# A change to a kernel

A Trainium2 kernel in raw Bass. Each change is traced through the code before it is run; then its result is given, and at the end why.

## The inputs

From the reference program:

~~~python
D_MODEL = 1024
BATCH = 1
SEQ = 256
DEPTH = 1
DEC_BATCH = 8
DEC_SEQ = 8
PAST_LEN = 2048
PAGE_SIZE = 128
MIX_WIDTH = D_MODEL
POOL_WIDTH = MIX_WIDTH // 2
GMLP_WIDTH = MIX_WIDTH - POOL_WIDTH
POOL_WINDOWS = (2, 4, 8, 16)
N_POOL_GROUPS = len(POOL_WINDOWS)
POOL_GROUP = POOL_WIDTH // N_POOL_GROUPS
POOL_HIST = max(POOL_WINDOWS) - 1
CHUNK = 128
N_GMLP_HEADS = 4
GMLP_HEAD = GMLP_WIDTH // N_GMLP_HEADS
IN_WIDTH = POOL_WIDTH + 2 * GMLP_WIDTH
N_EXPERT_GROUPS = 4
EXPERTS_PER_GROUP = 8
N_EXPERTS = N_EXPERT_GROUPS * EXPERTS_PER_GROUP
TOP_K_INNER = 2
D_EXPERT = D_MODEL // 2
PLE_DIM = 256
EPS = 1e-6
kernel_name = 'hybrid_pool_gmlp_hmoe_decode_step'
_drawn_inputs = setup_inputs
def setup_inputs(seed: int = 0) -> dict:
    key = jax.random.key(seed)
    ks = jax.random.split(key, 32)
    f = jnp.float32
    nrm = lambda k, shape, s: jax.random.normal(k, shape, f) * s
    gain = lambda k, shape: 1.0 + 0.05 * jax.random.normal(k, shape, f)
    return {
        'x_prompt': nrm(ks[0], (BATCH, SEQ, D_MODEL), 1.0),
        'x_sample': nrm(ks[1], (DEC_BATCH, DEC_SEQ, D_MODEL), 1.0),
        'state_pool': nrm(ks[2], (DEPTH, DEC_BATCH, POOL_HIST, POOL_WIDTH), 0.5),
        'p_prompt': nrm(ks[3], (DEPTH, BATCH, SEQ, PLE_DIM), 1.0),
        'p_sample': nrm(ks[4], (DEPTH, DEC_BATCH, DEC_SEQ, PLE_DIM), 1.0),
        'g_mix': gain(ks[5], (DEPTH, D_MODEL)),
        'w_in': nrm(ks[6], (DEPTH, D_MODEL, IN_WIDTH), D_MODEL ** -0.5),
        'w_pool': nrm(ks[7], (DEPTH, N_POOL_GROUPS, POOL_GROUP, POOL_GROUP), POOL_GROUP ** -0.5),
        'pool_scale': gain(ks[8], (DEPTH, POOL_WIDTH)),
        'g_v': gain(ks[9], (DEPTH, GMLP_WIDTH)),
        'b_v': nrm(ks[10], (DEPTH, GMLP_WIDTH), 0.02),
        'w_spatial': nrm(ks[11], (DEPTH, N_GMLP_HEADS, CHUNK, CHUNK), CHUNK ** -0.5),
        'b_spatial': gain(ks[12], (DEPTH, N_GMLP_HEADS, CHUNK)),
        'w_out': nrm(ks[13], (DEPTH, MIX_WIDTH, D_MODEL), MIX_WIDTH ** -0.5),
        'g_ffn': gain(ks[14], (DEPTH, D_MODEL)),
        'w_rg': nrm(ks[15], (DEPTH, D_MODEL, N_EXPERT_GROUPS), D_MODEL ** -0.5),
        'b_rg': nrm(ks[16], (DEPTH, N_EXPERT_GROUPS), 0.01),
        'w_re': nrm(ks[17], (DEPTH, D_MODEL, N_EXPERTS), D_MODEL ** -0.5),
        'b_re': nrm(ks[18], (DEPTH, N_EXPERTS), 0.01),
        'w_eg': nrm(ks[19], (DEPTH, N_EXPERTS, D_MODEL, D_EXPERT), D_MODEL ** -0.5),
        'w_eu': nrm(ks[20], (DEPTH, N_EXPERTS, D_MODEL, D_EXPERT), D_MODEL ** -0.5),
        'w_ed': nrm(ks[21], (DEPTH, N_EXPERTS, D_EXPERT, D_MODEL), D_EXPERT ** -0.5),
        'w_ple': nrm(ks[22], (DEPTH, PLE_DIM, D_MODEL), PLE_DIM ** -0.5),
        'g_ple': gain(ks[23], (DEPTH, D_MODEL)),
        'w_ple_gate': nrm(ks[24], (DEPTH, D_MODEL, D_MODEL), D_MODEL ** -0.5),
        'g_final': gain(ks[25], (D_MODEL,)),
    }
def setup_inputs(seed=0):
    import zlib
    import numpy as np
    out = dict(_drawn_inputs(seed))
    spreads = {}
    factors = {'b_v': 2.726, 'b_rg': 4.766, 'b_re': 5.126, 'g_ple': 7.73}
    for name, (base, spread) in spreads.items():
        noise = np.random.default_rng([zlib.crc32(name.encode()), seed]).standard_normal(out[name].shape)
        drawn = base * np.exp(spread * noise) if base else spread * noise
        out[name] = __import__('jax').numpy.asarray(drawn.astype(out[name].dtype))
    for name, factor in factors.items():
        out[name] = (out[name] * factor).astype(out[name].dtype)
    return out
~~~

## The kernel

This version passes the check below. Parts that the changes do not touch are left out, as marked.

~~~python
from contextlib import ExitStack
import numpy as np
import concourse.bass as bass
from concourse import mybir
from concourse.alu_op_type import AluOpType as ALU
ACT = mybir.ActivationFunctionType
AX = mybir.AxisListType
F32 = mybir.dt.float32
F32R = mybir.dt.float32r
BF16 = mybir.dt.bfloat16
I32 = mybir.dt.int32
U32 = mybir.dt.uint32
P = 128
D = 1024
KC = D // P
SEQ, DEC_B, DEC_L = 256, 8, 8
NS = DEC_B * DEC_L
NT = SEQ + NS
TILES = 3
ROWS = [P, P, NS]
W = 512
NG = 4
# ... lines 23 to 25 left out
EXT = EXT_S + DEC_B * EXT_B
# ... lines 27 to 31 left out
PASSES = -(-NT // SLOTS)
HALF = 64
PAIRS = NE // 2
RING = 6
BLOCK = 512
MBLOCKS = 8
UBLOCKS = 4
SBLOCKS = 3
SPLIT = SBLOCKS * BLOCK
UNITS = 12
# ... lines 42 to 45 left out
def need(eng, sem, value):
    if not (isinstance(value, int) and value <= 0):
        eng.wait_ge(sem, value)
def chain(eng, sem):
    count = [0]
    def link(ins):
        count[0] += 1
        ins.then_inc(sem, 1)
        eng.wait_ge(sem, count[0])
    return link
def build(nc, x_prompt, x_sample, state_pool, p_prompt, p_sample, g_mix, w_in, w_pool, pool_scale,
# ... lines 57 to 60 left out
    with ctx:
        ctx.enter_context(nc.allow_non_contiguous_dma(reason="small transposed weights"))
        def sem(name):
            return ctx.enter_context(nc.semaphore(name))
        hn_rows = nc.dram_tensor("hn_rows", (NT, D), F32, kind="Internal").ap()
        moe_rows = nc.dram_tensor("moe_rows", (2 * NT, D), F32, kind="Internal").ap()
# ... lines 67 to 71 left out
        w_in_v = w_in[0].rearrange("(p k) n -> p k n", k=KC)
        w_out_v = w_out[0].rearrange("(k p) n -> p k n", p=P)
        w_gate_v = w_ple_gate[0].rearrange("(p k) n -> p (k n)", k=KC)
        def sb(name, shape, dt=F32, stack=ctx):
            return stack.enter_context(nc.sbuf_tensor(name, shape, dt))
        ring = sb("ring", [P, RING, MBLOCKS * BLOCK])
        h = sb("h", [P, TILES, D])
        ple = sb("ple", [P, TILES, D])
        w_ple_sb = sb("w_ple_sb", [P, 2, D])
        xg = sb("xg", [2 * SLOTS, D])
# ... lines 82 to 93 left out
        with ExitStack() as mixer:
            def sa(name, shape, dt=F32):
                return sb(name, shape, dt, mixer)
            perm = sa("perm", [P, TILES, KC, P])
            nT = sa("nT", [P, KC, TILES * P])
            mixT = sa("mixT", [P, KC, NT])
            vt = sa("vt", [P, TILES, W])
            g_row = sa("g_row", [P, D])
            wsT = sa("wsT", [P, NG, P])
            rt = sa("rt", [P, KC, NG + NE])
            cols = sa("cols", [P, 4 + 4 * 16 + 16 + 6 * TILES + 2 * TILES])
            rows = sa("rows", [1, P + NG * P + NG * NS])
# ... lines 106 to 110 left out
        with ExitStack() as experts:
            hi = sb("hi", [P, HI_RING, SPLIT], F32R, experts)
            lo = sb("lo", [P, LO_RING, SPLIT], F32R, experts)
            xr = sb("xr", [P, KC, 2, 2, HALF], F32R, experts)
# ... lines 115 to 119 left out
            yc = sb("yc", [SLOTS, D], F32, experts)
            yo = sb("yo", [SLOTS, D], F32, experts)
        p_tok = mixT[:, 0:3, 0:PLE]
        pT = ple[:, 2, D - 2 * TILES * P:D].rearrange("p (k t) -> p k t", k=2)
        small_w = ring[:, 5, 0:2 * D]
        gv_row, bv_row = ring[:, 5, 2 * D:2 * D + W], ring[:, 5, 2 * D + W:3 * D]
        wsp = small_w[:, 0:W].rearrange("p (h s) -> p h s", h=NG)
        hist = small_w[0:DEC_B * HIST, W:2 * W]
        wpl = small_w[:, 2 * W:3 * W].rearrange("p (g d) -> p g d", g=NG)
        bd_raw, bd = (small_w[0:NS, a:a + NG * NS].rearrange("p (h t) -> p h t", h=NG)
                      for a in (3 * W, 3 * W + NG * NS))
# ... lines 131 to 137 left out
        bss = rows[0:1, P + NG * P:P + NG * (P + NS)]
        lgT = mixT[:, :, :].rearrange("p a b -> p (a b)")[0:NG + NE, 0:TILES * P]
        hp_out = perm[0:HIST, 0].rearrange("p a b -> p (a b)")[:, 0:W]
        a_new = perm[:, 0, NG:KC, 0:NS]
        hs_out = perm[0:NS, 1].rearrange("p a b -> p (a b)")[:, 0:W]
        junk = win[:, :, :, :].rearrange("p a g n -> p (a g n)")[:, 0:TILES * D].rearrange(
            "p (t d) -> p t d", t=TILES)
        zp = ext[:, :, HIST:EXT_S]
        zs = ext[:, :, EXT_S:EXT].rearrange("p g (b n) -> p g b n", b=DEC_B)
# ... lines 147 to 171 left out
        s_g, m_1, m_t, e_2 = (take_t(1) for _ in range(4))
        pen = take_t(NG)
        taken[0] += taken[0] % 2
        before, ones_b = low_ones[:, 0, :], low_ones[:, 1, :]
        tok_f = cols[:, 68:68 + 2 * TILES].rearrange("p (t c) -> p t c", t=TILES)
        ps = ctx.enter_context(nc.psum_tensor("ps", [P, 8, 512], F32))
# ... lines 178 to 183 stand in the diff
        gvb_in, bd_in = sem("gvb_in"), sem("bd_in")
        ple_in, last_in = sem("w_ple_in"), sem("last_half_in")
        raw_in = [sem(f"raw_in{s}") for s in range(RING)]
        ident_s, const_s, pool_c = sem("ident_ready"), sem("consts_ready"), sem("pool_chain")
        ws_masked, bd_ready = sem("ws_masked"), sem("bd_ready")
        vec_c, pass_c = sem("vector_chain"), sem("pass_chain")
        sq, ms, rt_s = sem("squares_summed"), sem("mean_squares"), sem("roots")
        normed, nT_s, nT_f = sem("rows_normed"), sem("normed_transposed"), sem("transposes_copied")
        pT_s, pT_f, ple_s, ple_f = sem("p_transposed"), sem("pT_copied"), sem("ple_done"), sem("ple_copied")
        ht_s, set_s, hist_f, wsp_f = sem("hist_in_transposed"), sem("setup_transposed"), sem("hist_copied"), sem("wsT_copied")
        a_s, a_f, v_s, v_f, u_s, u_f = (sem(n) for n in (
            "a_done", "a_copied", "v_done", "v_gelu", "u_done", "u_gelu"))
        v_ms, v_rt, v_n, v_out = sem("v_variance"), sem("v_root"), sem("v_normed"), sem("v_stored")
        hst_s, hst_f, hst_out = sem("hist_transposed"), sem("hist_rows_copied"), sem("hist_stored")
        pooled, pl_s, pl_f = sem("pooled"), sem("pool_mixed"), sem("pool_scaled")
        sp_s, sp_f, wo_s, h_s = sem("spatial_done"), sem("gated"), sem("w_out_done"), sem("h_ready")
# ... lines 200 to 207 left out
        turns = sem("pool_turns")
        pass_done, scattered, experts_done = sem("pass_done"), sem("all_scattered"), sem("experts_done")
        hi_ready, lo_ready, unit_done = sem("hi_ready"), sem("lo_ready"), sem("unit_done")
        gu_copied, t_done, silu_done, h_step, hr_ready = (sem(n) for n in (
            "gate_up_copied", "gate_up_transposed", "silu_done", "hidden_step", "hidden_ready"))
        y_copied, y_added, y_scat = sem("y_copied"), sem("y_added"), sem("y_scattered")
# ... lines 214 to 220 stand in the diff
        tr2, cp2, gt_s, sig_s, h3_s, y_s, out_s = (sem(n) for n in (
            "transposed2", "copied2", "gate_done", "sigmoid_done", "h_final", "y_ready", "y_stored"))
        block = ctx.enter_context(nc.Block())
        def over_pass(eng, one_pass):
            one_pass(0)
            eng.wait_ge(most_r, 1)
            busiest = eng.value_load(most[0:1, 0:1], min_val=0, max_val=NT)
            with eng.If(busiest > SLOTS):
                with eng.Fori(1, PASSES) as q:
                    with eng.If(busiest > q * SLOTS):
                        one_pass(q)
            return busiest
        def over_rounds(eng, q, step):
            step(q * ROUNDS, 0, q, True, False)
            with eng.Fori(1, PAIRS) as i:
                step(q * ROUNDS + i, i, q, False, False)
            step(q * ROUNDS + PAIRS, PAIRS, q, False, True)
        def has(u, first, last):
            down_b = u // 2 == 2
            return down_b if last else not (first and down_b)
        def counted(u, first, last):
            return {(True, False, 3): 3, (False, True, 4): 5, (False, True, 5): 7}.get((first, last, u), 1)
        def wait_for_buffer(eng, n, u, last, size):
            if last:
                eng.wait_ge(unit_done, n * UNITS + u - 3 - size)
            elif not (isinstance(n, int) and n * UNITS + u < size):
                eng.wait_ge(unit_done, n * UNITS + u - size + 1)
        @block.sync
        def _(sp):
            for t, r in enumerate(ROWS):
                sp.dma_start(h[0:r, t, :], x_rows[t]).then_inc(x_in[t], 16)
                if t == 0:
                    sp.dma_start(g_row[:, :], g_mix.partition_broadcast(P).rearrange(
                        "q o d -> q (o d)")).then_inc(g_row_in, 16)
            for slot, part in enumerate((0, 2, 1)):
                sp.dma_start(ring[:, slot, :].rearrange("p (k n) -> p k n", k=KC),
                             w_in_v[:, :, part * W:(part + 1) * W]).then_inc(raw_in[slot], 16)
                if slot == 0:
# ... lines 259 to 261 left out
                    sp.dma_start(wsp, w_spatial[0].rearrange("h t s -> t h s")).then_inc(setup_in, 16)
            for s in range(2):
                sp.dma_start(ring[:, 3 + s, :].rearrange("p (k n) -> p k n", k=4),
# ... lines 265 to 269 left out
            expert_w = [w_eg[0].rearrange("e (p k) n -> e p (k n)", k=KC),
                        w_eu[0].rearrange("e (p k) n -> e p (k n)", k=KC),
                        w_ed[0].rearrange("e (p j) n -> e p (j n)", j=4)]
            def load_round(n, i, q, first, last):
                for slot in range(RING):
                    if has(2 * slot, first, last):
                        sp.wait_ge(wo_s, 3)
                        sp.wait_ge(unit_done, (n - 1) * UNITS + 2 * slot + 2)
                        kind, of_b = ((0, 0), (1, 0), (2, -1), (0, 1), (1, 1), (2, 0))[slot]
                        src = expert_w[kind][bass.ds(i * 2 + of_b, 1), :, :].rearrange("o p n -> (o p) n")
                        if last:
                            cut = UBLOCKS * BLOCK
                            sp.dma_start(ring[:, slot, 0:cut], src[:, 0:cut]).then_inc(raw_in[slot], 16)
                            sp.dma_start(ring[:, slot, cut:], src[:, cut:]).then_inc(last_in, 16)
                        else:
                            sp.dma_start(ring[:, slot, :], src).then_inc(raw_in[slot], 16)
            def store_mixer():
                sp.wait_ge(hst_f, 2)
# ... lines 288 to 293 left out
                sp.dma_start(new_vchunk[0].rearrange("b l w -> (b l) w"), vt[0:NS, 2, :]).then_inc(v_out, 16)
            def store_hn():
                for t, r in enumerate(ROWS):
                    sp.wait_ge(normed, 3 + t + 1)
                    sp.dma_start(hn_rows[t * P:t * P + r, :],
                                 perm[0:r, t].rearrange("p k q -> p (k q)")).then_inc(hn_out, 16)
            def first_round(n, i, q, first, last):
                for slot, tenant, count, kind, e in ((0, a_s, NG, 0, 0), (1, v_s, TILES, 1, 0),
                                                     (5, pl_s, NG, 2, 0), (3, wo_s, TILES, 0, 1),
                                                     (4, wo_s, TILES, 1, 1)):
                    sp.wait_ge(tenant, count)
                    sp.dma_start(ring[:, slot, :], expert_w[kind][e]).then_inc(raw_in[slot], 16)
                    if slot == 1:
                        store_mixer()
                store_hn()
            def one_pass(q):
                def step(n, i, q, first, last):
                    (first_round if isinstance(n, int) and n == 0 else load_round)(n, i, q, first, last)
# ... lines 312 to 316 left out
            for s in range(2):
                sp.wait_ge(unit_done, UNITS * (PAIRS - 1) + 2 * (3 + s) + 2)
                sp.dma_start(ring[:, 3 + s, :], w_gate_v[:, 4 * D * s:4 * D * (s + 1)]).then_inc(gate_in, 16)
            sp.wait_ge(unit_done, UNITS * PAIRS)
            for c, g in enumerate((g_ple, g_final.rearrange("(o d) -> o d", o=1))):
                sp.dma_start(ring[:, 5, c * D:(c + 1) * D], g.partition_broadcast(P).rearrange(
                    "q o d -> q (o d)")).then_inc(gl_in, 16)
            sp.wait_ge(y_scat, 16 * NE)
# ... lines 325 to 331 stand in the diff
            sp.wait_ge(out_s, 16 * TILES)
            sp.wait_ge(hst_out, 32)
            sp.wait_ge(hist_kept, 16)
            sp.wait_ge(v_out, 16)
        @block.gpsimd
        def _(pool):
# ... lines 338 to 341 left out
            link(nc.gpsimd.memset(bd_raw, 0.0))
            for b in range(DEC_B):
                pool.dma_start(bd_raw[DEC_L * b:DEC_L * (b + 1), :, DEC_L * b:DEC_L * (b + 1)],
                               w_spatial[0].rearrange("h t s -> t h s")[0:DEC_L, :, 0:DEC_L]).then_inc(bd_in, 16)
# ... lines 346 to 358 left out
            pool.wait_ge(wsp_f, 2)
            nc.gpsimd.affine_select(out=bd, in_=bd, compare_op=ALU.is_ge, fill=0.0, base=0,
                                    pattern=[[0, NG], [1, NS]], channel_multiplier=-1).then_inc(bd_ready, 1)
            pool.wait_ge(row_in_s, 16)
            nc.gpsimd.tensor_copy(
                bss.rearrange("p (h b l) -> p h b l", h=NG, b=DEC_B),
                bsp[:, :, 0:DEC_L].unsqueeze(2).to_broadcast([1, NG, DEC_B, DEC_L])).then_inc(bd_ready, 1)
# ... lines 366 to 368 left out
            pool.wait_ge(pooled, NG + 1)
# ... lines 370 to 376 left out
            nc.gpsimd.affine_select(out=before, in_=ones_b, compare_op=ALU.is_gt, fill=0.0, base=0,
# ... lines 378 to 381 left out
            def gather(x, i):
# ... lines 383 to 388 left out
                for e in range(2):
                    nc.gpsimd.indirect_dma_start(
                        xg[e * SLOTS:(e + 1) * SLOTS, :], None, hn_rows,
                        bass.IndirectOffsetOnAxis(cur[:, e:e + 1].bitcast(U32), 0),
                        bounds_check=NT - 1, oob_is_err=False).then_inc(x_gath, 16)
            def scatter(x, i):
# ... lines 395 to 400 left out
                nc.gpsimd.indirect_dma_start(
                    moe_rows, bass.IndirectOffsetOnAxis(cur[:, 2:3].bitcast(U32), 0), yo[:, :], None,
                    bounds_check=2 * NT - 1, oob_is_err=False).then_inc(y_scat, 16)
            def step(n, i, q, first, last):
                if first:
# ... lines 406 to 409 left out
                if not first:
# ... lines 411 to 437 left out
        def _(pe):
            mm = nc.tensor.matmul
            def tr(out, in_):
                k = in_.shape[0]
                return nc.tensor.transpose(out, in_, ident[0:k, 0:k])
            pe.wait_ge(ident_s, 1)
            def transposes(t, r, bank, m):
                for k in range(KC):
                    last = tr(ps[:, bank + k // 4, (k % 4) * P:(k % 4) * P + m], perm[0:m, t, k, :])
                return last
            for t, r in enumerate(ROWS):
# ... lines 449 to 451 left out
                transposes(t, r, 4 + 2 * (t % 2), r).then_inc(nT_s, 1)
            w_a, w_v, w_u = (ring[:, s, :].rearrange("p (k n) -> p k n", k=KC) for s in range(3))
            pe.wait_ge(nT_f, 3)
            pe.wait_ge(raw_in[0], 16)
            for g in range(NG):
                for k in range(KC):
                    last = mm(ps[:, 4 + g, 0:NT], w_a[:, k, g * P:(g + 1) * P], nT[:, k, 0:NT],
                              start=k == 0, stop=k == KC - 1)
                last.then_inc(a_s, 1)
            pe.wait_ge(p_in, 16 * TILES)
            for t, r in enumerate(ROWS):
                for k in range(2):
                    n = 2 * t + k
                    last = tr(ps[:, n // 4, (n % 4) * P:(n % 4) * P + r],
                              p_tok[0:r, t, :].rearrange("p (q k) -> p k q", k=2)[:, k, :])
            last.then_inc(pT_s, 1)
            pe.wait_ge(setup_in, 32)
            for g in range(NG):
# ... lines 470 to 476 stand in the diff
            pe.wait_ge(hist_f, 1)
            for t, r in enumerate(ROWS):
                for k in range(KC):
                    last = mm(ps[0:r, t, :], nT[:, k, t * P:t * P + r], w_v[:, k, :],
                              start=k == 0, stop=k == KC - 1)
                last.then_inc(v_s, 1)
            pe.wait_ge(raw_in[2], 16)
            pe.wait_ge(wsp_f, 1)
            for g in range(NG):
                if g:
                    pe.wait_ge(a_f, g)
                for k in range(KC):
# ... lines 489 to 506 stand in the diff
            pe.wait_ge(const_s, 3)
            pe.wait_ge(row_in_s, 16)
            pe.wait_ge(u_f, 1)
            for g in range(NG):
                for c in range(2):
                    out = ps[:, g // 2, (g % 2) * SEQ + c * P:(g % 2) * SEQ + (c + 1) * P]
                    mm(out, vt[:, c, g * P:(g + 1) * P], wsT[:, g, :], start=True, stop=False)
                    mm(out, ones, bsp[:, g, :], start=False, stop=True)
                out = ps[:, 3, g * NS:(g + 1) * NS]
# ... lines 516 to 542 stand in the diff
                    last = mm(ps[0:NG + NE, LOGITS, t * P:t * P + r], rt[:, k, :], nT[:, k, t * P:t * P + r],
                              start=k == 0, stop=k == KC - 1)
                last.then_inc(lgT_s, 1)
            w_out_product(0, P)
            w_out_product(1, P)
            turn_hn(0, P)
            w_out_product(2, NS)
# ... lines 550 to 553 left out
            turn_hn(2, NS)
            logits(2, NS)
            pe.wait_ge(lgT_f, 1)
            for t in range(TILES):
                last = tr(ps[:, LOGIT_ROWS, t * (NG + NE):(t + 1) * (NG + NE)], lgT[:, t * P:(t + 1) * P])
            last.then_inc(lg_s, 1)
            def ple_product(n):
                t, half = n // 2, n % 2
# ... lines 562 to 565 left out
                for k in range(2):
                    done = mm(ps[0:ROWS[t], ple_bank[n], :], pT[:, k, t * P:t * P + ROWS[t]],
                              w_ple_sb[:, k, half * BLOCK:(half + 1) * BLOCK], start=k == 0, stop=k == 1)
# ... lines 569 to 572 left out
            for t in range(TILES):
                for c in range(t + 1):
                    mm(ps[:, PLACES, t * NE:(t + 1) * NE], before if c == t else ones_b, memb[:, c, :],
                       start=c == 0, stop=c == t)
            for c in range(TILES):
                last = mm(ps[:, PLACES, TILES * NE:(TILES + 1) * NE], ones_b, memb[:, c, :],
                          start=c == 0, stop=c == TILES - 1)
            last.then_inc(pos_s, 1)
            def pick_slots(q, n):
                bank, experts_n = ((FIRST_IDX, 2), (IDX, NE))[n]
                pe.wait_ge(sel_r, 2 * q + n + 1)
                for e in range(experts_n):
                    for t in range(TILES):
                        last = mm(ps[0:SLOTS, bank, 3 * e:3 * e + 3], sel[:, t, :, e], tok[:, t, :],
                                  start=t == 0, stop=t == TILES - 1)
                last.then_inc(idx_s, 1)
            def turn_x(x):
                pe.wait_ge(x_gath, (x + 1) * 32)
                for k in range(KC):
                    last = tr(p_x[:, k // 4, (k % 4) * P:(k % 4) * P + 2 * SLOTS],
                              xg[:, k * P:(k + 1) * P])
                last.then_inc(x_done, 1)
            def multiply(n, u, first, last):
                pe.wait_ge(lo_ready, n * UNITS + u + 1)
                slot, e, down = u // 2, u // 6, u % 6 >= 4
                for b in range(UBLOCKS):
# ... lines 599 to 607 left out
                    cut = slice(b * BLOCK, (b + 1) * BLOCK)
                    if b < SBLOCKS:
                        mm(out, parts, hi[:, u % HI_RING, cut], start=begin, stop=False)
                        done = mm(out, parts, lo[:, u % LO_RING, cut], start=False, stop=end)
                    else:
                        done = mm(out, z, ring[:, slot, blk * BLOCK:(blk + 1) * BLOCK],
                                  start=begin, stop=end)
                done.then_inc(unit_done, counted(u, first, last))
            def turn_hidden(x):
# ... lines 617 to 620 left out
                for c in range(2):
                    for j in range(4):
                        done = mm(p_t[:, c, j, :], gu[:, c, j, :], fold[:, :], start=True, stop=True)
                done.then_inc(t_done, 1)
            def step(n, i, q, first, last):
# ... lines 626 to 628 left out
                for u in range(UNITS):
                    if not has(u, first, last):
                        continue
                    if u == 4:
                        pe.wait_ge(hr_ready, x)
                        pe.wait_ge(y_added, x - 1)
                    if u == 10:
                        turn_x(n + 1)
                        pe.wait_ge(hr_ready, x + 1)
                        need(pe, y_added, x)
# ... lines 639 to 645 stand in the diff
            def one_pass(q):
                pick_slots(q, 0)
                if isinstance(q, int):
                    for n in (1, 2, 3):
                        ple_product(n)
                pe.wait_ge(most_r, 1)
# ... lines 652 to 664 left out
            for t, r in enumerate(ROWS):
                pe.wait_ge(cp2, t + 1)
                for half in range(2):
                    for k in range(KC):
                        w = ring[:, 3 + k // 4, (k % 4) * D + half * BLOCK:(k % 4) * D + (half + 1) * BLOCK]
                        last = mm(ps[0:r, 2 * t + half, :], nT[:, k, t * P:t * P + r], w,
                                  start=k == 0, stop=k == KC - 1)
                    last.then_inc(gt_s, 1)
                    if half == 0 and t < TILES - 1:
                        turn_rows(t + 1, ROWS[t + 1])
        @block.scalar
        def _(act):
            acti = nc.scalar.activation
            def norm(t, r, col, s_sq, s_ms, s_rt, base):
                acti(junk[0:r, t, :], h[0:r, t, :], ACT.Square,
                     accum_out=stat[0:r, col, t:t + 1]).then_inc(s_sq, 1)
                act.wait_ge(s_ms, base + t + 1)
                acti(stat[0:r, col + 2, t:t + 1], stat[0:r, col + 1, t:t + 1], ACT.Sqrt).then_inc(s_rt, 1)
# ... lines 683 to 686 left out
            act.dma_start(wpl, w_pool[0].rearrange("g c d -> c g d")).then_inc(wpl_in, 16)
            act.dma_start(bsp, b_spatial).then_inc(row_in_s, 16)
            act.dma_start(b_col[0:NG, :], b_rg.rearrange("o n -> n o")).then_inc(b_in, 16)
            act.dma_start(b_col[NG:NG + NE, :], b_re.rearrange("o n -> n o")).then_inc(b_in, 16)
            act.dma_start(gv_row, g_v.partition_broadcast(P).rearrange("q o d -> q (o d)")).then_inc(gvb_in, 16)
            act.dma_start(bv_row, b_v.partition_broadcast(P).rearrange("q o d -> q (o d)")).then_inc(gvb_in, 16)
            act.dma_start(rt[:, :, 0:NG], w_rg[0].rearrange("(p k) n -> p k n", k=KC)).then_inc(small_in, 16)
            act.dma_start(rt[:, :, NG:NG + NE], w_re[0].rearrange("(p k) n -> p k n", k=KC)).then_inc(small_in, 16)
# ... lines 695 to 700 stand in the diff
            act.wait_ge(v_ms, 3)
            acti(stat[:, 6, :], stat[:, 5, :], ACT.Sqrt).then_inc(v_rt, 1)
            for g in range(NG):
                act.wait_ge(u_s, g + 1)
# ... lines 705 to 712 stand in the diff
                acti(mixT[:, g, :], ps[:, 4 + g, 0:NT], ACT.Copy, scale=psc[:, g:g + 1]).then_inc(pl_f, 1)
            for t, r in enumerate(ROWS):
                act.wait_ge(h_s, t + 1)
                norm(t, r, 8, sq, ms, rt_s, 3)
            act.wait_ge(ex_in, 1)
            acti(grp_w[:, :, :], grp_x[:, :, :], ACT.Exp).then_inc(ge_s, 1)
            act.wait_ge(ex2_in, 1)
            acti(e_2[:, :, :], m_t[:, :, :], ACT.Exp).then_inc(e2_s, 1)
            def copy_ple(n):
                t, half = n // 2, n % 2
                act.wait_ge(ple_s, n + 1)
                acti(ple[0:ROWS[t], t, half * BLOCK:(half + 1) * BLOCK], ps[0:ROWS[t], ple_bank[n], :],
                     ACT.Copy).then_inc(ple_f, 1)
            def high_x(n):
                act.wait_ge(x_done, n + 1)
                for e in range(2):
                    last = acti(xr[:, :, e, 0, 0:SLOTS],
                                p_x.rearrange("p b (k s) -> p (b k) s", s=P)[:, :, e * SLOTS:(e + 1) * SLOTS],
                                ACT.Copy)
                last.then_inc(xhi_done, 1)
            def copy_y(x, units):
                act.wait_ge(unit_done, units)
                need(act, y_added, x)
                acti(yc[:, :].rearrange("p (b n) -> p b n", b=2), p_y[HALF:HALF + SLOTS, :, :],
                     ACT.Copy).then_inc(y_copied, 1)
            def high_w(n, i, q, u, first, last):
# ... lines 739 to 743 left out
                off = (u % 2) * UBLOCKS * BLOCK
                acti(hi[:, u % HI_RING, :], ring[:, u // 2, off:off + SPLIT],
                     ACT.Copy).then_inc(hi_ready, counted(u, first, last))
            def copy_gu(n, x, u):
                c = (u % 6) // 2
                act.wait_ge(unit_done, n * UNITS + u + 1)
                if c == 0:
                    need(act, t_done, x)
                acti(gu[:, c, :, :].rearrange("p j q -> p q j"),
                     p_gu[:, c, :].rearrange("p (q j) -> p q j", j=4), ACT.Copy).then_inc(gu_copied, 1)
            def silu(x):
                act.wait_ge(t_done, x + 1)
                need(act, hr_ready, x)
                acti(sg[:, :, :], p_t[:, 0], ACT.Silu).then_inc(silu_done, 1)
            def step(n, i, q, first, last):
                x = (q * PAIRS + i) * 2
                def high(*units):
                    for u in units:
# ... lines 762 to 767 stand in the diff
                    high(0)
                    copy_ple(0)
                    high(1)
                    for m in (1, 2, 3):
                        copy_ple(m)
# ... lines 773 to 776 left out
                    high(2)
                elif not last:
                    high_x(n)
                    high(0, 1, 2)
                if not first:
                    copy_y(x - 2, (n - 1) * UNITS + 12)
                if not last:
# ... lines 784 to 789 stand in the diff
                    high(6, 7)
                    copy_gu(n, x, 3)
                    high(8, 9)
                if not first:
                    copy_y(x - 1, n * UNITS + 6)
                if not last:
                    high(10)
                    silu(x)
                    high(11)
# ... lines 799 to 805 left out
            for t, r in enumerate(ROWS):
                act.wait_ge(scale2, t + 1)
                sig = (mixT[0:r, :, :].rearrange("p a b -> p (a b)") if t != 1 else win_flat[0:r, :])[:, 0:D]
                for half in range(2):
                    act.wait_ge(gt_s, 2 * t + half + 1)
                    acti(sig[:, half * BLOCK:(half + 1) * BLOCK], ps[0:r, 2 * t + half, :], ACT.Sigmoid,
                         scale=stat[0:r, 3, t:t + 1]).then_inc(sig_s, 1)
                acti(stat[0:1, 13, t:t + 1], stat[0:1, 14, t:t + 1], ACT.Sqrt)
                act.wait_ge(h3_s, 2 * t + 2)
                acti(ext_flat[0:r, 0:D], h[0:r, t, :], ACT.Square,
                     accum_out=stat[0:r, 8, t:t + 1]).then_inc(sq2, 1)
                act.wait_ge(ms2, 3 + t + 1)
                acti(stat[0:r, 10, t:t + 1], stat[0:r, 9, t:t + 1], ACT.Sqrt).then_inc(rt2, 1)
        @block.vector
        def _(dve):
            V = nc.vector
            link = chain(dve, vec_c)
            def mean_square(t, r, col, s_sq, s_ms, base):
                dve.wait_ge(s_sq, base + t + 1)
                V.tensor_scalar(stat[0:r, col + 1, t:t + 1], stat[0:r, col, t:t + 1], 1.0 / D, EPS,
                                ALU.mult, ALU.add).then_inc(s_ms, 1)
            def norm_rows(t, r, col, s_sq, s_ms, s_rt, base, gain, out, done):
# ... lines 828 to 831 left out
                if out is None:
                    out = perm[0:r, t].rearrange("p k q -> p q k")
                    src = src.rearrange("p (q k) -> p q k", k=KC)
                    g = g.rearrange("p (q k) -> p q k", k=KC)
                V.scalar_tensor_tensor(out=out, in0=src, scalar=stat[0:r, col + 3, t:t + 1], in1=g,
                                       op0=ALU.mult, op1=ALU.mult).then_inc(done, 1)
            def copy_turned(t, m, bank):
                V.tensor_copy(nT[:, :, t * P:t * P + m],
                              ps[:, bank:bank + 2, :].rearrange("p b (k s) -> p (b k) s", s=P)[:, :, 0:m]
                              ).then_inc(nT_f, 1)
# ... lines 842 to 846 left out
            for t, r in enumerate(ROWS):
                dve.wait_ge(nT_s, t + 1)
                copy_turned(t, r, 4 + 2 * (t % 2))
# ... lines 850 to 854 left out
            for g in range(NG):
                dve.wait_ge(a_s, g + 1)
                V.tensor_copy(zp[:, g, :], ps[:, 4 + g, 0:SEQ])
                V.tensor_copy(a_new[:, g, :], ps[:, 4 + g, SEQ:NT])
                V.tensor_copy(zs[:, g, :, HIST:EXT_B],
                              ps[:, 4 + g, SEQ:NT].rearrange("p (b l) -> p b l", b=DEC_B)).then_inc(a_f, 1)
# ... lines 861 to 867 left out
            for g in range(NG):
                last = V.tensor_copy(zs[:, g, :, 0:HIST],
                                     ps[:, 2, g * P:g * P + DEC_B * HIST].rearrange("p (b r) -> p b r", b=DEC_B))
# ... lines 871 to 873 left out
            for w in range(NG):
                d, dst = 1 << w, win[:, w % 2]
                a = 2 * d - 1
                link(V.tensor_tensor(dst[:, w:NG, a:EXT], src[:, w:NG, a:EXT], src[:, w:NG, a - d:EXT - d],
                                     ALU.add))
                src = dst
            for g in range(NG):
                s = win[:, g % 2, g, :]
                V.scalar_tensor_tensor(out=mixT[:, g, 0:SEQ], in0=s[:, HIST:EXT_S], scalar=1.0 / (2 << g),
                                       in1=zp[:, g, :], op0=ALU.mult, op1=ALU.subtract)
                link(V.scalar_tensor_tensor(
                    out=mixT[:, g, SEQ:NT].rearrange("p (b l) -> p b l", b=DEC_B),
                    in0=s[:, EXT_S:EXT].rearrange("p (b n) -> p b n", b=DEC_B)[:, :, HIST:EXT_B],
                    scalar=1.0 / (2 << g), in1=zs[:, g, :, HIST:EXT_B], op0=ALU.mult, op1=ALU.subtract))
                link(V.tensor_tensor(mixT[:, g, 0:16], s[:, HIST:HIST + 16], inv_n[:, g, :], ALU.mult))
                V.tensor_tensor(mixT[:, g, 0:16], mixT[:, g, 0:16], zp[:, g, 0:16],
                                ALU.subtract).then_inc(pooled, 1)
            for t, r in enumerate(ROWS):
# ... lines 892 to 894 left out
                V.tensor_scalar(stat[0:r, 5, t:t + 1], mv[0:r, t, 1:2], EPS, None, ALU.add).then_inc(v_ms, 1)
# ... lines 896 to 898 left out
            for t, r in enumerate(ROWS):
# ... lines 900 to 902 left out
                V.tensor_tensor(vt[0:r, t, :], vt[0:r, t, :], bv_row[0:r], ALU.add).then_inc(v_n, 1)
            dve.wait_ge(hst_s, 1)
            V.tensor_copy(hp_out, ps[0:HIST, 7, :]).then_inc(hst_f, 1)
            V.tensor_copy(hs_out, ps[0:NS, 2, :]).then_inc(hst_f, 1)
            V.tensor_scalar(stat[:, 15, :], stat[:, 15, :], 1.0, None, ALU.mult).then_inc(pooled, 1)
            dve.wait_ge(sp_s, 1)
            dve.wait_ge(u_f, NG)
            V.tensor_tensor(mixT[:, NG:KC, 0:SEQ], mixT[:, NG:KC, 0:SEQ],
                            ps[:, 0:2, :].rearrange("p b (g s) -> p (b g) s", g=2), ALU.mult).then_inc(sp_f, 1)
            V.tensor_tensor(mixT[:, NG:KC, SEQ:NT], mixT[:, NG:KC, SEQ:NT],
                            ps[:, 3, 0:NG * NS].rearrange("p (g s) -> p g s", g=NG), ALU.mult).then_inc(sp_f, 1)
            dve.wait_ge(hst_out, 32)
            dve.wait_ge(g_row_in, 32)
            for t, r in enumerate(ROWS):
# ... lines 917 to 930 stand in the diff
                            ALU.add).then_inc(lgT_f, 1)
            def bc(a, n):
                return a.to_broadcast([P, TILES, n])
            def groups(a):
                return a.rearrange("p t (g e) -> p t g e", g=NG)
# ... lines 936 to 951 left out
            link(V.tensor_scalar(pen, pen, -1.0, BIG, ALU.add, ALU.mult))
            for t in range(TILES):
                last = V.tensor_tensor(groups(em)[:, t], groups(le)[:, t],
                                       pen[:, t, :].unsqueeze(2).to_broadcast([P, NG, NE // NG]), ALU.add)
# ... lines 956 to 966 left out
            link(V.tensor_tensor(memb, oh1, oh2, ALU.add))
            V.memset(memb[NS:P, 2, :], 0.0).then_inc(memb_s, 1)
            dve.wait_ge(memb_s, 1)
            link(V.tensor_scalar(tmp, memb, -NOWHERE, NOWHERE, ALU.mult, ALU.add))
            link(V.tensor_copy(tok[:, :, 2:3], top_n[:, :, 1:2]))
            dve.wait_ge(pos_s, 1)
            link(V.tensor_tensor(place[:, :, :], tmp,
                                 ps[:, PLACES, 0:TILES * NE].rearrange("p (t e) -> p t e", t=TILES), ALU.add))
# ... lines 975 to 980 left out
            def first_slots(q, step):
# ... lines 982 to 986 left out
                step(V.tensor_scalar(r_a[:, 0:2], out[:, :, 0], float(EMPTY), None, ALU.add))
                V.tensor_tensor(row_in[:, 0:2], r_a[:, 0:2], out[:, :, 1], ALU.add).then_inc(rows_r, 1)
            def all_slots(q, step):
# ... lines 990 to 992 left out
                step(V.tensor_scalar(r_a, out[:, :, 0], float(EMPTY), None, ALU.add))
                step(V.tensor_tensor(r_a, r_a, out[:, :, 1], ALU.add))
                step(V.tensor_tensor(r_b, out[:, :, 2], e_row[0:SLOTS, :], ALU.is_equal))
                V.tensor_copy(row_in[:, 0:NE], r_a)
                V.scalar_tensor_tensor(out=row_out[:, 0:NE], in0=r_b, scalar=float(NT), in1=r_a,
                                       op0=ALU.mult, op1=ALU.add).then_inc(rows_r, 1)
# ... lines 999 to 1003 left out
            link(V.tensor_reduce(s_g, grp_w, AX.X, ALU.add))
            dve.wait_ge(e2_s, 1)
            link(V.tensor_scalar(m_1, e_2, 1.0, None, ALU.add))
# ... lines 1007 to 1009 left out
            def low_x(x):
                dve.wait_ge(xhi_done, x + 1)
                src = p_x.rearrange("p b (k s) -> p (b k) s", s=P)
                for e in range(2):
# ... lines 1014 to 1016 left out
                    last = V.tensor_copy(xz[:, :, e, 0:SLOTS], src[:, UBLOCKS - 1:KC:UBLOCKS, cut])
                last.then_inc(xr_ready, 1)
            def add_y(x):
                dve.wait_ge(y_copied, x + 1)
                need(dve, y_scat, x * 16)
                V.tensor_tensor(yo[:, :].rearrange("p (b n) -> p b n", b=2), p_y[0:SLOTS, :, :],
                                yc[:, :].rearrange("p (b n) -> p b n", b=2), ALU.add).then_inc(y_added, 1)
            steps = [link]
            def low_w(n, u, first, last):
                dve.wait_ge(hi_ready, n * UNITS + u + 1)
                wait_for_buffer(dve, n, u, last, LO_RING)
                off = (u % 2) * UBLOCKS * BLOCK
                V.tensor_tensor(lo[:, u % LO_RING, :], ring[:, u // 2, off:off + SPLIT],
                                hi[:, u % HI_RING, :].bitcast(F32),
                                ALU.subtract).then_inc(lo_ready, counted(u, first, last))
            def hidden(x, units):
                dve.wait_ge(silu_done, x + 1)
                need(dve, unit_done, units)
# ... lines 1035 to 1040 left out
            def step(n, i, q, first, last):
                x = (q * PAIRS + i) * 2
                def low(*units):
                    for u in units:
                        low_w(n, u, first, last)
                if isinstance(n, int) and n == 0:
                    dve.wait_ge(v_out, 16)
                    dve.wait_ge(wo_s, 3)
                    low(0, 1)
                    low_x(0)
                    choose(NE)
                    low(2)
                elif not last:
                    low_x(q * PAIRS + i)
                    low(0, 1)
# ... lines 1056 to 1061 stand in the diff
                    low(3)
                if first:
# ... lines 1064 to 1070 stand in the diff
                    add_y(x - 1)
                if not last:
                    low(10)
                    hidden(x, n * UNITS + 6)
                    low(11)
            def one_pass(q):
                if not isinstance(q, int):
# ... lines 1078 to 1082 left out
                        dve.wait_ge(pass_c, (q - 1) * each + count[0])
                    step_q(V.tensor_scalar(place[:, :, :], place[:, :, :], float(-SLOTS), None, ALU.add))
                    first_slots(q, step_q)
                    steps[0] = step_q
                over_rounds(dve, q, step)
            over_pass(dve, one_pass)
# ... lines 1089 to 1096 stand in the diff
                    dve.wait_ge(h2_s, 2 * t + c + 1)
                V.tensor_tensor(perm[0:r, t].rearrange("p k q -> p q k"),
                                h[0:r, t, :].rearrange("p (q k) -> p q k", k=KC),
                                ring[0:r, 5, 0:D].rearrange("p (q k) -> p q k", k=KC), ALU.mult).then_inc(nrm2, 1)
                mean_square(t, r, 0, sq2, ms2, 0)
                dve.wait_ge(rt2, t + 1)
# ... lines 1103 to 1106 left out
            for t, r in enumerate(ROWS):
                sig = (mixT[0:r, :, :].rearrange("p a b -> p (a b)") if t != 1 else win_flat[0:r, :])[:, 0:D]
                for half in range(2):
                    cut = slice(half * BLOCK, (half + 1) * BLOCK)
                    dve.wait_ge(sig_s, 2 * t + half + 1)
                    link(V.tensor_tensor(ple[0:r, t, cut], ple[0:r, t, cut], sig[:, cut], ALU.mult))
                    V.tensor_tensor(h[0:r, t, cut], h[0:r, t, cut], ple[0:r, t, cut], ALU.add).then_inc(h3_s, 1)
                norm_rows(t, r, 8, sq2, ms2, rt2, 3, ring[:, 5, D:2 * D], ple[0:r, t, :], y_s)
# ... lines 1115 to 1117 left out
_OUTS = [(1, SEQ, D), (DEC_B, DEC_L, D), (1, 1, HIST, W), (1, DEC_B, HIST, W), (1, DEC_B, DEC_L, W)]
# ... lines 1119 to 1133 left out
~~~

## The check

Each version is built for the chip and then run in the instruction-level simulator with its race detector on. The run must end, and the outputs must be finite and agree with the reference within bounds. A version can fail by a data race, a semaphore race, a deadlock, NaN or inf, wrong values, a read of memory that it has not written, or a refusal by the build. The simulator fills memory that was never written with NaN and refuses most reads of bytes that still belong to an earlier tile.

## Change 1, to the kernel above

~~~diff
--- before.py
+++ after.py
@@ -178,6 +178,7 @@
         p_gu, p_t, p_y, p_x = ps[:, 0:2, :], ps[:, 2, :], ps[:, 3:5, :], ps[:, 5:7, :]
         IDX, FIRST_IDX, LOGITS, LOGIT_ROWS, PLACES = 7, 4, 6, 7, 5
         p_t = p_t[:, 0:2 * 4 * SLOTS].rearrange("p (g j s) -> p g j s", g=2, j=4)
+        h_bank, hn_bank = (4, 2, 0), (6, 4, 2)
         x_in = [sem(f"x_in{t}") for t in range(TILES)]
         g_row_in, p_in, small_in, row_in_s = sem("g_row_in"), sem("p_in"), sem("small_in"), sem("bias_in")
         setup_in, wpl_in = sem("setup_in"), sem("w_pool_in")
@@ -214,7 +215,7 @@
         cur_in, cur_out, x_gath = sem("gather_rows_set"), sem("scatter_rows_set"), sem("x_gathered")
         x_done, xhi_done, xr_ready = sem("x_transposed"), sem("x_high"), sem("x_ready")
         scale2 = sem("gate_scale")
-        moe_in = [sem(f"moe_in{t}") for t in range(TILES)]
+        moe_in = [[sem(f"moe_in{t}_{c}") for c in range(2)] for t in range(TILES)]
         gate_in, gl_in = sem("gate_in"), sem("last_gains_in")
         h2_s, sq2, ms2, rt2, nrm2 = (sem(n) for n in (
             "moe_added", "squares2", "mean_squares2", "roots2", "rows_gained"))
@@ -325,7 +326,7 @@
             for t, r in enumerate(ROWS):
                 for c in range(2):
                     sp.dma_start(ring[0:r, c, t * D:(t + 1) * D],
-                                 moe_rows[c * NT + t * P:c * NT + t * P + r, :]).then_inc(moe_in[t], 16)
+                                 moe_rows[c * NT + t * P:c * NT + t * P + r, :]).then_inc(moe_in[t][c], 16)
             for t, r in enumerate(ROWS):
                 sp.wait_ge(y_s, t + 1)
                 sp.dma_start(y_rows[t], ple[0:r, t, :]).then_inc(out_s, 16)
@@ -470,7 +471,11 @@
                 last = tr(ps[:, 2, g * P:g * P + DEC_B * HIST], hist[:, g * P:(g + 1) * P])
             last.then_inc(ht_s, 1)
             for g in range(NG):
-                last = tr(ps[:, 3, g * P:(g + 1) * P], wsp[:, g, :])
+                tr(ps[:, 3, g * P:(g + 1) * P], wsp[:, g, :])
+            pe.wait_ge(bd_in, 16 * DEC_B)
+            pe.wait_ge(a_f, NG)
+            for g in range(NG):
+                last = tr(ps[0:NS, 7, g * NS:(g + 1) * NS], bd_raw[:, g, :])
             last.then_inc(set_s, 1)
             pe.wait_ge(raw_in[1], 16)
             pe.wait_ge(pT_f, 1)
@@ -489,18 +494,19 @@
                     last = mm(ps[:, 3 + g, 0:NT], w_u[:, k, g * P:(g + 1) * P], nT[:, k, 0:NT],
                               start=k == 0, stop=k == KC - 1)
                 last.then_inc(u_s, 1)
-            pe.wait_ge(a_f, NG)
+            pe.wait_ge(wsp_f, 2)
             pe.wait_ge(v_f, 3)
-            pe.wait_ge(bd_in, 16 * DEC_B)
-            for g in range(NG):
-                last = tr(ps[0:NS, 0, g * NS:(g + 1) * NS], bd_raw[:, g, :])
-            last.then_inc(set_s, 1)
             for g in range(NG):
                 tr(ps[0:HIST, 7, g * P:(g + 1) * P], ext[:, g, EXT_S - HIST:EXT_S])
             for g in range(NG):
                 last = tr(ps[0:NS, 2, g * P:(g + 1) * P], a_new[:, g, :])
             last.then_inc(hst_s, 1)
-            pe.wait_ge(wsp_f, 2)
+            pe.wait_ge(wpl_in, 16)
+            pe.wait_ge(pooled, NG)
+            pe.wait_ge(u_f, NG)
+            pe.wait_ge(hst_f, 1)
+            for g in range(NG):
+                mm(ps[:, 4 + g, 0:NT], wpl[:, g, :], mixT[:, g, :], start=True, stop=True).then_inc(pl_s, 1)
             pe.wait_ge(v_n, 3)
             pe.wait_ge(ws_masked, 1)
             pe.wait_ge(bd_ready, 2)
@@ -516,27 +522,22 @@
                 mm(out, vt[0:NS, 2, g * P:(g + 1) * P], bd[:, g, :], start=True, stop=False)
                 last = mm(out, ones, bss[:, g * NS:(g + 1) * NS], start=False, stop=True)
             last.then_inc(sp_s, 1)
-            pe.wait_ge(wpl_in, 16)
-            pe.wait_ge(pooled, NG)
-            pe.wait_ge(u_f, NG)
-            pe.wait_ge(hst_f, 1)
-            for g in range(NG):
-                mm(ps[:, 4 + g, 0:NT], wpl[:, g, :], mixT[:, g, :], start=True, stop=True).then_inc(pl_s, 1)
             pe.wait_ge(raw_in[3], 16)
             pe.wait_ge(raw_in[4], 16)
             pe.wait_ge(pl_f, NG)
-            pe.wait_ge(sp_f, 2)
             pe.wait_ge(hst_f, 2)
             def w_out_product(t, r):
-                for half in range(2):
-                    for k in range(KC):
-                        w = ring[:, 3 + k // 4, (k % 4) * D + half * BLOCK:(k % 4) * D + (half + 1) * BLOCK]
-                        last = mm(ps[0:r, 2 * t + half, :], mixT[:, k, t * P:t * P + r], w,
-                                  start=k == 0, stop=k == KC - 1)
+                for n in range(2 * KC):
+                    half, k = ((n // 4) % 2, n % 4 + n // KC * 4) if t == 0 else (n // KC, n % KC)
+                    if t == 0 and n == KC:
+                        pe.wait_ge(sp_f, 2)
+                    w = ring[:, 3 + k // 4, (k % 4) * D + half * BLOCK:(k % 4) * D + (half + 1) * BLOCK]
+                    last = mm(ps[0:r, h_bank[t] + half, :], mixT[:, k, t * P:t * P + r], w,
+                              start=k == 0, stop=k == KC - 1)
                 last.then_inc(wo_s, 1)
             def turn_hn(t, r):
                 pe.wait_ge(normed, 3 + t + 1)
-                transposes(t, r, (6, 0, 2)[t], r).then_inc(nT_s, 1)
+                transposes(t, r, hn_bank[t], r).then_inc(nT_s, 1)
             def logits(t, r):
                 pe.wait_ge(nT_f, 3 + t + 1)
                 for k in range(KC):
@@ -639,7 +640,7 @@
                     if not last and u == 6:
                         turn_hidden(x)
                     multiply(n, u, first, last)
-                    if first and u == 1:
+                    if first and u == 3:
                         pick_slots(q, 1)
                 if not last:
                     turn_hidden(x + 1)
@@ -695,6 +696,7 @@
             act.dma_start(psc, pool_scale[0].rearrange("(g p) -> p g", p=P)).then_inc(small_in, 16)
             act.wait_ge(set_s, 1)
             acti(wsT[:, :, :], ps[:, 3, :].rearrange("p (h t) -> p h t", h=NG), ACT.Copy).then_inc(wsp_f, 1)
+            acti(bd, ps[0:NS, 7, 0:NG * NS].rearrange("p (h t) -> p h t", h=NG), ACT.Copy).then_inc(wsp_f, 1)
             for t, r in enumerate(ROWS):
                 act.wait_ge(v_s, t + 1)
                 acti(vt[0:r, t, :], ps[0:r, t, :], ACT.Gelu_apprx_tanh).then_inc(v_f, 1)
@@ -705,8 +707,6 @@
                 if g == 0:
                     act.wait_ge(pT_s, 1)
                 acti(mixT[:, NG + g, :], ps[:, 3 + g, 0:NT], ACT.Gelu_apprx_tanh).then_inc(u_f, 1)
-            act.wait_ge(set_s, 2)
-            acti(bd, ps[0:NS, 0, 0:NG * NS].rearrange("p (h t) -> p h t", h=NG), ACT.Copy).then_inc(wsp_f, 1)
             act.wait_ge(small_in, 48)
             for g in range(NG):
                 act.wait_ge(pl_s, g + 1)
@@ -762,6 +762,8 @@
                         high_w(n, i, q, u, first, last)
                 if not first:
                     copy_gu(n - 1, x - 1, 9)
+                if last:
+                    high(4, 5)
                 if isinstance(n, int) and n == 0:
                     act.wait_ge(hn_out, 16 * TILES)
                     act.wait_ge(lg_s, 1)
@@ -784,6 +786,7 @@
                     high(3)
                 if not first:
                     silu(x - 1)
+                if not (first or last):
                     high(4, 5)
                 if not last:
                     copy_gu(n, x, 1)
@@ -917,14 +920,14 @@
                 dve.wait_ge(wo_s, t + 1)
                 V.tensor_tensor(h[0:r, t, :].rearrange("p (b n) -> p b n", b=2),
                                 h[0:r, t, :].rearrange("p (b n) -> p b n", b=2),
-                                ps[0:r, 2 * t:2 * t + 2, :], ALU.add).then_inc(h_s, 1)
+                                ps[0:r, h_bank[t]:h_bank[t] + 2, :], ALU.add).then_inc(h_s, 1)
                 if t:
                     dve.wait_ge(nT_s, 3 + t)
-                    copy_turned(t - 1, P, (6, 0)[t - 1])
+                    copy_turned(t - 1, P, hn_bank[t - 1])
                 norm_rows(t, r, 8, sq, ms, rt_s, 3, g_row, None, normed)
             V.memset(lgT[:, NT:TILES * P], 0.0)
             dve.wait_ge(nT_s, 6)
-            copy_turned(2, NS, 2)
+            copy_turned(2, NS, hn_bank[2])
             dve.wait_ge(lgT_s, TILES)
             dve.wait_ge(b_in, 32)
             V.tensor_scalar(lgT[:, 0:NT], ps[0:NG + NE, LOGITS, 0:NT], b_col[:, :], None,
@@ -1056,6 +1059,8 @@
                     if first:
                         choose(NE)
                     low(2)
+                if last:
+                    low(4)
                 if not first:
                     add_y(x - 2)
                 if not last:
@@ -1064,7 +1069,7 @@
                     all_slots(q, steps[0])
                 if not first:
                     hidden(x - 1, n * UNITS)
-                    low(4, 5)
+                    low(*((5,) if last else (4, 5)))
                 if not last:
                     low(6, 7, 8, 9)
                 if not first:
@@ -1089,8 +1094,8 @@
             V.memset(spare[:, 1:2], 0.0).then_inc(experts_done, 1)
             dve.wait_ge(gl_in, 32)
             for t, r in enumerate(ROWS):
-                dve.wait_ge(moe_in[t], 32)
                 for c in range(2):
+                    dve.wait_ge(moe_in[t][c], 16)
                     V.scalar_tensor_tensor(out=h[0:r, t, :], in0=ring[0:r, c, t * D:(t + 1) * D],
                                            scalar=cw[0:r, c, t:t + 1], in1=h[0:r, t, :], op0=ALU.mult,
                                            op1=ALU.add).then_inc(h2_s, 1)
~~~

### Trace

1. Hunks in order.
- a. New `h_bank = (4, 2, 0)`, `hn_bank = (6, 4, 2)`.
- b. `moe_in` becomes one semaphore per (t, c); the sync loads and the vector waits follow (16 each).
- c. PE: the `bd_raw` transposes move up, write bank 7 instead of 0, behind `bd_in` and `a_f >= NG`; `set_s` now gets one increment.
- d. PE: `wsp_f >= 2` moves before the hist transposes; the pool matmuls (banks 4..7, `pl_s`) move before the spatial matmuls.
- e. `w_out_product` uses `h_bank`; for t=0 it interleaves two groups and waits `sp_f >= 2` at n=8. `turn_hn` uses `hn_bank`.
- f. `pick_slots(q, 1)` moves from u=1 to u=3.
- g. ACT: the `bd` copy follows the `wsT` copy and reads bank 7.
- h. Last round: ACT `high(4, 5)` and DVE `low(4)` move earlier.
- i. DVE reads `h_bank`, `hn_bank`.

2. Hunks c, g: does the bank 7 write meet DVE's copies of `a`? The third copy of g=3 carries `a_f` = 4, and PE waits `a_f >= NG` first. Closed. `set_s` rides on the last matmul, which per the Trainium skill, "PSUM — Partial Sum Buffer", completes in program order, so bank 3 and bank 7 are both written when `set_s >= 1` passes. `bd_in` reaches 128 from gpsimd DMAs issued after a memset; the printed `bd_in` lines wait on no PE result; lines 338-341 are left out. DVE's `a_f` needs only `a_s` and `nT_s` in printed lines (850-854 left out).

3. The count on `wsp_f`: `wsT` copy gives 1, `bd` copy gives 2, both from ACT in queue order as before. Does `w_u` overwrite bank 7 before the `bd` copy reads it? It writes `3 + g` = 3..6 only. The next bank 7 write is the hist transpose, behind the moved `wsp_f >= 2`. The `w_u` write into bank 3 waits `wsp_f >= 1`, and ACT is then reading bank 7, another bank. The removed block carried `a_f`, `bd_in` and `wsp_f` waits; all three survive earlier in the stream.

4. Pool matmuls moved up. Banks 4..6 were read by the u Gelus (`u_f >= NG`), bank 7 by `hp_out` (`hst_f >= 1`). Is there a cycle? `hst_f` comes on DVE after `v_n`, which needs `v_rt` from ACT, issued before the u Gelus; `hst_s` is already issued by PE. `pooled` = 4 precedes `v_ms` on DVE. No cycle. The spatial matmuls write banks 0, 1, 3 while ACT reads 4..7 and DVE reads 2: disjoint. Banks 0, 1 were freed by `v_f >= 3`, bank 3 by `u_f`.

5. `w_out_product(0, P)` by hand. n=0..3: half 0, k 0..3, bank 4. n=4..7: half 1, k 0..3, bank 5. n=8..11: half 0, k 4..7. n=12..15: half 1, k 4..7. `start` falls at n=0 and n=4, in different banks, so neither clears the other's written-bits. k 0..3 read `mixT` written by ACT, covered by `pl_f >= NG`, which also frees banks 4, 5. k 4..7 read the gated `mixT`, behind `sp_f >= 2` at n=8. t=1 writes banks 2, 3: `hst_f >= 2` and `sp_f >= 2` have both passed.

6. PE order and banks: wout0→4,5; wout1→2,3; turn_hn0→6,7; wout2→0,1; lines 550-553 left out (they must supply `turn_hn(1)` and two `logits` for `nT_s` = 6 and `lgT_s` = 3); turn_hn2→2,3; logits→6.
- turn_hn0 into 6, 7: last reader ACT, `pl_f`. Closed.
- wout2 into 0, 1: last reader the gating, `sp_f`. Before, these would have been banks 4, 5.
- turn_hn1 into 4, 5: DVE's t=0 add read them, and `normed >= 5` is later on DVE; already `normed >= 4` follows `h_s` = 1 through `sq`, `ms`, `rt_s`.
- turn_hn2 into 2, 3: DVE's t=1 add precedes `normed` = 5.
- logits(0) into bank 6 waits `nT_f >= 4`, the copy out of 6, 7.
DVE's reads match: t=1 `nT_s >= 4` reads 6; t=2 `nT_s >= 5` reads 4; `nT_s >= 6` reads 2.

7. Later writers of these banks: `PLACES` = 5, `FIRST_IDX` = 4 and `ple_bank` (definition left out) come after `lgT_f >= 1`, which DVE raises after all three `copy_turned`. Those writes are therefore behind every read of step 6.

8. Do the `wo_s`, `pl_s` tenants of `first_round` still hold? Slot 5 is reloaded on `pl_s >= NG`: `(5, pl_s, NG, 2, 0)`. Slot 5 holds `small_w`: `wsp`, `hist`, `wpl`, `bd_raw`, `bd`, plus `gv_row`, `bv_row`. `bd` is `small_w[0:NS, 1792:2048]`, since 3·512 + 4·64 = 1792. Before the change the pool matmuls came after the spatial ones, so `pl_s` = 4 meant the matmuls reading `bd[:, g, :]` were complete.

9. After the change `pl_s` = 4 is raised before `pe.wait_ge(v_n, 3)`, `bd_ready >= 2` and the matmuls `mm(out, vt[0:NS, 2, ...], bd[:, g, :], ...)`. What else has SP waited for before the slot 5 load? `a_s >= 4`, `v_s >= 3`, then `store_mixer`: `hst_f >= 2`, lines 288-293 left out, and the `vt` store. These stores concern `hst_f` and `v_n` data; no printed line names `sp_s` or `sp_f`. The `wo_s >= 3` waits belong to slots 3 and 4, issued after slot 5.

10. Which slot 5 readers are covered? `gv_row`, `bv_row`: `hst_f` = 2 follows the `v_n` loop on DVE. `wsp`, `hist`, `bd_raw`, `wpl`: earlier matmuls than `pl_s` = 4. The PE read of `bd` is not: the DMA `ring[:, 5, :] <- expert_w[2][0]` writes all 4096 columns on 128 partitions, including 1792..2047, and nothing orders it with that read. The gpsimd `affine_select` on `bd` is also at stake: PE waits `bd_ready` only after `pl_s`, so only left-out lines could cover it. This is an unordered write against a read in SBUF.

11. Hunk f: `pick_slots(q, 1)` writes bank 7 and waits `sel_r >= 2q + 2`. DVE runs `low(3)` and then `all_slots`, which reads the result (lines 990-992 left out); `lo_ready` for u=3 comes before it, so PE can reach the moved call. No cycle in printed lines.

12. Hunk h, last round. ACT: `high(4)` counts 5, `high(5)` counts 7, total 12 as before. Its buffer wait is `unit_done >= n·12 + u − 3 − size`, units of the previous round. Does u=4 need anything later on ACT? PE's u=4 waits `hr_ready >= x`, which needs `silu(x − 1)`, issued after `high(4, 5)`; those need previous-round units, so with ring size of at least 2 (`HI_RING` left out) ACT gets through. DVE's `low(4)` waits on `hi_ready` n·12+5 and a previous-round unit. Unresolved only through the unseen size.

13. Hunk b: three more semaphores; each load has its own, and the wait of 16 is the full count.

14. Weighing. The PSUM reassignments close line by line. The move of the pool matmuls leaves `pl_s` = 4 no longer covering the read of `bd` in ring slot 5, and that missing order exists on every schedule. It arises in the mixer, before the last-round question of step 12. Forecast: the race detector reports the slot 5 expert load against the spatial matmuls' read of `bd`, unless the left-out `store_mixer` lines wait on spatial completion.

Verdict before the run: it fails with a data race (chance of passing: 12 in 100).

### Result

The version failed with a data race.

~~~text
RaceCondition: Single-core race (core 0)
WRITE(ring) without proper synchronization with prior op READ(ring) which is PE instruction #147, but this WRITE is only synchronized with PE instructions through #142. The current op is SDMA packets on HWDGE queue of SP (qSPDynamicHW) engines 0,1,2,3,4,5,6,7,8,9,10,11,12,13,14,15 (#22 on engine 0).
Prior Instruction I-869 :  PE Matmult out=[dt.float32@ps_set+1536:[[4096, 128], [1, 64]]] in=[dt.float32@ring_set+22272:[[24576, 64], [1, 64]], dt.float32@vt_set+1024:[[1536, 64], [1, 128]]] start_tensor_calc=True stop_tensor_calc=False tile_size=(64, 128) tile_position=(0, 0) 
Current Instruction I-80 :  SP DMACopy wait:S[pool_mixed]>=4 out=[dt.float32@ring_set+20480:[[24576, 128], [1, 4096]]] in=[dt.float32@in_w_ed_dram_set:[[4096, 128], [1, 4096]]] queue=qSPDynamicHW mode=Copy oob_is_err=True cce_op=AluOpType.bypass single_packet=False ant_dge_precooked=True  update:S[raw_in5]+=16
~~~

## Trying a fix

Steps 8 to 10 found this fault. PE instruction #147 is the g=0 read of `bd`: `ring` offset 22272 is 20480 + 1792. The DMA's `pool_mixed` >= 4 reaches only #142. Slot 5 must wait on `sp_s`, raised after every `bd` read and after the pool matmuls.

~~~diff
--- before.py
+++ after.py
@@ -301,5 +301,5 @@
             def first_round(n, i, q, first, last):
                 for slot, tenant, count, kind, e in ((0, a_s, NG, 0, 0), (1, v_s, TILES, 1, 0),
-                                                     (5, pl_s, NG, 2, 0), (3, wo_s, TILES, 0, 1),
+                                                     (5, sp_s, 1, 2, 0), (3, wo_s, TILES, 0, 1),
                                                      (4, wo_s, TILES, 1, 1)):
                     sp.wait_ge(tenant, count)
~~~

`sp_s` rises once, on the last spatial matmul; PE queue order puts the pool matmuls, and with them the readers of `wpl`, before it. PE has also passed `bd_ready >= 2` and `v_n >= 3`, covering the Pool writes and the gain rows. No printed wait on that path needs the slot 5 load, so a new cycle is unlikely. The remaining risk is a later fault the race hid, chiefly the last round and its unseen ring sizes. Chance of passing: 88 in 100.

The patched version failed with a data race.

~~~text
RaceCondition: Single-core race (core 0)
WRITE(lo) without proper synchronization with prior op READ(lo) which is PE instruction #2094, but this WRITE is only synchronized with PE instructions through #2080.
Prior Instruction I-1409 :  PE Matmult out=[dt.float32@ps_set+1536:[[4096, 128], [1, 512]]] in=[dt.float32r@lo_set+2560:[[4608, 128], [1, 512]], dt.float32r@hr_set+128:[[512, 128], [1, 128]]] start_tensor_calc=False stop_tensor_calc=False tile_size=(128, 128) tile_position=(0, 0) 
Current Instruction I-3051 : DVE TensorTensor out=[dt.float32r@lo_set+1536:[[4608, 128], [1, 1536]]] in=[dt.float32@ring_set+8192:[[24576, 128], [1, 1536]], dt.float32@hi_set:[[6144, 128], [1, 1536]]] op=AluOpType.subtract  update:S[lo_ready]+=5
~~~

### A second try, on top of the first

The slot 5 race no longer shows; a second fault that it hid does. In `lo` a row of 4608 over `SPLIT` = 1536 gives `LO_RING` = 3, so the last round's `low(4)` writes buffer 4 % 3 = 1, at 1536. PE #2094 reads 2560, block 2 of that buffer. Its last tenant is u=10 of the round before, done at `unit_done` = 12n - 1. `wait_for_buffer` asks for 12n + 4 - 3 - 3 = 12n - 2, which covers only u=9. For `hi`, 6144 / 1536 = 4 buffers, and 12n - 3 is right for u=8. Formerly `low(4)` came after waits for 12n, among them the one in `hidden(x - 1, n * UNITS)`; the early `high(4, 5)` and `low(4)` of hunk h exposed the formula. A repair must count by buffer: `u % size - size + 1` gives -1 and 0 for `lo`, -3 and -2 for `hi`. Mending the formula keeps the early `low(4)` and also corrects u=5.

~~~diff
--- before.py
+++ after.py
@@ -244,5 +244,5 @@
         def wait_for_buffer(eng, n, u, last, size):
             if last:
-                eng.wait_ge(unit_done, n * UNITS + u - 3 - size)
+                eng.wait_ge(unit_done, n * UNITS + u % size - size + 1)
             elif not (isinstance(n, int) and n * UNITS + u < size):
                 eng.wait_ge(unit_done, n * UNITS + u - size + 1)
~~~

The wait of 12n - 1 makes `low(4)` follow u=10, the last reader of its buffer; `hi` keeps its counts. A deadlock is the new risk: PE reaches u=10 of the previous round on `hr_ready`, `y_added` and `lo_ready` counts that DVE raised in the step before, so DVE does not wait on its own later work. The gather for `turn_x` rests partly on left-out lines, and another hidden fault remains possible, but neither looks likely. Chance of passing: 89 in 100.

The patched version passed the check.

The run confirms both repairs together; the version was not run on a chip. The patch cures both faults. The formula gives exactly the tenant's count for rings of 3 and 4. That the `hi` writes call `wait_for_buffer` is not printed (lines 739 to 743 are left out), so what is said of `hi` rests on that. The overlaps that the patch removes were not in the kernel before the change: there the slot 5 load already followed the spatial matmuls, and `low(4)` already followed the whole previous round. Both tries say "must" too strongly: a wait on `wo_s` would also order the slot 5 load, and a wait for 12n ahead of `low(4)` would also order that write. `low(5)` uses the same mended line, though `hidden` already waits for 12n; no run tested that case alone.

## Why change 1 failed

The rule for both faults, where the readers are on another engine than the one that issues the overwrite: an overwrite must be ordered after every reader of the old bytes, by its own wait or by an earlier one, and a semaphore count serves only while reaching it implies that those readers are done. Before the change, the pool matmuls followed the spatial ones on PE, so `pl_s` = 4 also covered `bd`. The Trainium skill, "TensorE: Matmul & The Clock Gate", states that matmuls complete in program order, so `sp_s` covers the earlier `wpl` reads as well.

The second fault is a count in `wait_for_buffer`. The last round runs only units 4 and 5, so the tenant has to be found by buffer, as the last unit of the previous round with the same `u % size`. The old expression gave that for a ring of 4 and one unit too few for a ring of 3. Full-round waits ahead of `low(4)`, the one in `hidden` among them, made up the missing unit until hunk h moved `high(4, 5)` and `low(4)` earlier.

A chip would be exposed to both (not run): engines synchronize only through semaphores, so a new weight could replace data before PE reads it.

The trace in hindsight. Steps 8 to 10 decided the first race, and the message names that pair. The first result settles the doubt in steps 9 and 14: the left-out `store_mixer` lines did not order the load behind the `bd` read. Steps 2, 6, 7, 11 and 12 rested on left-out lines or definitions. The gpsimd `affine_select` concern in step 10 is not reported; the repaired wait covers it, since PE waits `bd_ready >= 2` before `sp_s`.

Step 12 checked the last-round wait for deadlock, not for buffer reuse, so its "Unresolved only through the unseen size" was false: the reuse of the `lo` buffer was open too, and it turned on `LO_RING`, which the step does not name. Deadlock was not the trouble: the second run raced on `lo` there.

To carry over. When work is reordered on an engine, list every wait on the moved work's semaphore, especially before DMA loads that reuse a buffer, and check that this wait or another still orders the overwrite after the readers of every view aliased into that buffer. When a buffer write is moved earlier, recount its own wait for each ring size: a wait that it used to follow, and now precedes, may have been covering a short count.
